# A change to a kernel

A Trainium2 kernel in raw Bass. Each change is traced through the code before it is run; then its result is given, and at the end why.

## The inputs

From the reference program:

~~~python
D_MODEL = 1024
BATCH = 1
SEQ = 128
DEPTH = 2
DEC_BATCH = 1
DEC_SEQ = 512
PAST_LEN = 128
GRID_W = 64
HEAD_DIM = 64
ROPE_BASE = 10000.0
Q_BLOCK = 128
NORM_EPS = 1e-6
NEG_INF = -1e30
DA_HEADS = 4
DA_QK = 32
DA_V = 2 * DA_QK
NA_HEADS = 4
NA_WIN_R = 8
NA_WIN_C = 16
NA_QCOLS = 16
NA_KCOLS = 2 * NA_WIN_C
SW_HEADS = 4
SW_KV_HEADS = 2
SW_WINDOW = 128
SW_BLOCK = SW_WINDOW
MLA_HEADS = 4
MLA_Q_RANK = 256
MLA_KV_RANK = 128
MLA_NOPE = 64
MLA_ROPE = 32
MLA_V = 64
N_BRANCH = 4
BRANCH_WIDTH = D_MODEL // 4
N_EXPERTS = 16
EC_CAPACITY = 2
D_EXPERT = 1024
IN_SIZES = (
    DA_HEADS * 2 * DA_QK, DA_HEADS * 2 * DA_QK, DA_HEADS * DA_V,
    NA_HEADS * HEAD_DIM, NA_HEADS * HEAD_DIM, NA_HEADS * HEAD_DIM,
    SW_HEADS * HEAD_DIM, SW_KV_HEADS * HEAD_DIM, SW_KV_HEADS * HEAD_DIM,
    MLA_Q_RANK, MLA_KV_RANK, MLA_ROPE,
)
IN_DIM = sum(IN_SIZES)
kernel_name = "hybrid_diffusion_prefix_step"
~~~

The reference program's inputs, by name, type and shape:

~~~text
x_prompt: float32 [1, 128, 1024]
x_sample: float32 [1, 512, 1024]
cache_diff_k: float32 [1, 2, 128, 4, 64]
cache_diff_v: float32 [1, 2, 128, 4, 64]
cache_na_k: float32 [1, 2, 128, 4, 64]
cache_na_v: float32 [1, 2, 128, 4, 64]
cache_swa_k: float32 [1, 2, 128, 2, 64]
cache_swa_v: float32 [1, 2, 128, 2, 64]
cache_mla_ckv: float32 [1, 2, 128, 128]
cache_mla_kpe: float32 [1, 2, 128, 32]
c: float32 [1, 1024]
c_ctx: float32 [1024]
w_mod: float32 [2, 1024, 6144]
b_mod: float32 [2, 6144]
g_norm1: float32 [2, 1024]
g_norm2: float32 [2, 1024]
w_in: float32 [2, 1024, 2464]
da_lambda: float32 [2, 4, 32]
da_subln: float32 [2, 64]
na_rpb: float32 [2, 4, 15, 31]
sw_sink: float32 [2, 4]
mla_q_norm: float32 [2, 256]
mla_w_uq: float32 [2, 256, 384]
mla_kv_norm: float32 [2, 128]
mla_w_ukv: float32 [2, 128, 512]
w_gate: float32 [2, 1024, 4096]
w_branch: float32 [2, 4, 256, 1024]
w_out: float32 [2, 1024, 1024]
w_router: float32 [2, 1024, 16]
w_e_gate: float32 [2, 16, 1024, 1024]
w_e_up: float32 [2, 16, 1024, 1024]
w_e_down: float32 [2, 16, 1024, 1024]
g_final: float32 [1024]
~~~

## The kernel

This version passes the check below. Parts that the changes do not touch are left out, as marked.

~~~python
import math
from contextlib import ExitStack
import numpy as np
import concourse.bass as bass
from concourse import mybir
F32 = mybir.dt.float32
F32R = mybir.dt.float32r
U32 = mybir.dt.uint32
ALU = mybir.AluOpType
ACT = mybir.ActivationFunctionType
AX = mybir.AxisListType
D, L, P = 1024, 2, 128
NS, NP = 512, 128
T = (NS + NP) // P
TS = NS // P
KD = D // P
# ... lines 17 to 20 left out
NE, DE, CAP_S, CAP_P = 16, 1024, 64, 16
# ... lines 22 to 28 left out
NQ = KD // KC
# ... lines 30 to 131 left out
    use, freed, full, at, before, last, open_at = {}, {}, {}, {}, {}, [None, None], None
# ... lines 133 to 183 left out
def hybrid_step(nc, x_prompt, x_sample, cache_diff_k, cache_diff_v, cache_na_k, cache_na_v, cache_swa_k,
# ... lines 185 to 191 left out
    with ctx:
        def sb(name, shape, dt=F32):
            return ctx.enter_context(nc.sbuf_tensor(name, shape, dt))
        def sem(name):
            return ctx.enter_context(nc.semaphore(name))
# ... lines 197 to 206 left out
        hT = [sb("hT_high", [P, KD, T * P], F32R), sb("hT_low", [P, KD, T * P], F32R)]
# ... lines 208 to 244 left out
        mergedT = hT
# ... lines 246 to 251 left out
        affT = sigr[0:NE, 1024:1024 + T * P]
        w_r = sigr[:, 1664:1792].rearrange("p (k n) -> p k n", k=KD)
        w_r2 = [over("w_r_high", [P, KD, NE], sig_at, 1792), over("w_r_low", [P, KD, NE], sig_at, 1920)]
# ... lines 255 to 257 left out
        xeT = [over("xeT_high", [P, 2, KD, CAP], U_at, 2048), over("xeT_low", [P, 2, KD, CAP], U_at, 3328)]
        hid = U[:, 4608:5632]
        hidT = [over("hidT_high", [P, KD, CAP], U_at, 5632), over("hidT_low", [P, KD, CAP], U_at, 6272)]
# ... lines 261 to 264 left out
        ident = sb("ident", [P, P])
# ... lines 266 to 269 left out
        rpad = sb("rpad", [HEADS * 15, 127])
        rraw = sb("rraw", [HEADS * 15, 31])
        modcol = sb("modcol", [P, L * 6 * KD * 2])
        amod = sb("amod", [P, L * 2 * KD * 2])
        gn_col = sb("gn_col", [P, L * 2, KD])
        cT = sb("cT", [P, 2, KD])
        csf = sb("csf", [P, KD, 2])
        csT = sb("csT", [P, KD, 4], F32R)
        bm = U[0:4, 0:2048].rearrange("p (b n) -> p b n", b=2)
        modrow = U[0:4, 2048:4096].rearrange("p (b n) -> p b n", b=2)
        modsum = U[0:2, 4096:5120]
        pair_sum = sb("pair_sum", [4, 2])
        st = sb("st", [P, 160])
        ss, var, sd, rstd = st[:, 0:5], st[:, 5:10], st[:, 10:15], st[:, 15:20]
        s10, v10, r10 = st[:, 20:30], st[:, 30:40], st[:, 40:50]
        s20, v20, r20 = st[:, 50:70], st[:, 70:90], st[:, 90:110]
        mx, negm, sm = st[:, 110:118], st[:, 118:126], st[:, 126:134]
        rinv, cmap, es = st[:, 134:142], st[:, 142:146], st[:, 154:158]
        lam, neglam = st[:, 148:150], st[:, 150:151]
        lg = sb("lg", [P, T, NE])
        lgs = sb("lgs", [P, 2, T])
        gateT = sb("gateT", [CAP, NE])
        idxT = sb("idxT", [CAP, NE], U32)
        gate_c = sb("gate_c", [CAP, 2])
        idx_s = sb("idx_s", [CAP, 2, 2], U32)
        idx_g = sb("idx_g", [CAP, 2, 2], U32)
        ps = [ctx.enter_context(nc.psum_tensor(f"bank{i}", [P, 1024], F32)) for i in range(4)]
        def bank(i, a=0, b=NW):
            return ps[i // 2][:, NW * (i % 2) + a:NW * (i % 2) + b]
        const_in = sem("const_in")
        ring_full = [sem(f"ring_full{i}") for i in range(RING)]
        ring_used = sem("ring_used")
        high_done, low_dve, low_pool = sem("high_done"), sem("low_dve"), sem("low_pool")
        small_in = sem("small_in")
        bm_full = [sem(f"bm_full{i}") for i in range(2)]
        cs_ready, bm_zero, pair_ready = sem("cs_ready"), sem("bm_zero"), sem("pair_ready")
        mod_row, mod_tr, mod_col = sem("mod_row"), sem("mod_tr"), sem("mod_col")
        mod_sum, mod_out = sem("mod_sum"), sem("mod_out")
        sum_ready = sem("sum_ready")
        amod_ready = sem("amod_ready")
        x_in = [sem(f"x_in{i}") for i in range(T)]
        mod_done = sem("mod_done")
        var_ready, sd_ready, xn_ready = sem("var_ready"), sem("sd_ready"), sem("xn_ready")
        norm_tr, norm_high, norm_low = sem("norm_tr"), sem("norm_high"), sem("norm_low")
        tile_full, tile_act, tile_dve = sem("tile_full"), sem("tile_act"), sem("tile_dve")
        c_var, c_sd, cn_ready = sem("c_var"), sem("c_sd"), sem("cn_ready")
        kpe_ready = sem("kpe_ready")
        rope_a, rope_c = sem("rope_a"), sem("rope_c")
        kv_out = {br: sem(f"kv_out_{br}") for br in "DABC"}
        x_out = sem("x_out")
        xn_out, y_done = ([sem(f"{n}{i}") for i in range(2)] for n in ("xn_out", "y_done"))
        ct_tr, ct_ev = sem("ct_tr"), sem("ct_ev")
        qm_full, qm_ready = sem("qm_full"), sem("qm_ready")
        vm_full, vm_ev = sem("vm_full"), sem("vm_ev")
        lam_z, lam_e, lam_ready = sem("lam_z"), sem("lam_e"), sem("lam_ready")
        s_full, s_max, p_ready, w_ready = sem("s_full"), sem("s_max"), sem("p_ready"), sem("w_ready")
        es_ready = sem("es_ready")
        t_full, t_act, t_dve = sem("t_full"), sem("t_act"), sem("t_dve")
        o_full, o_ev = sem("o_full"), sem("o_ev")
        pad_ready, pad_out = sem("pad_ready"), sem("pad_out")
        natab_in = [sem(f"natab_in{i}") for i in range(2)]
        on_var, on_sd, on_ready = sem("on_var"), sem("on_sd"), sem("on_ready")
        ot_high = sem("ot_high")
        g_add = sem("g_add")
# ... lines 334 to 339 stand in the diff
        xe_in = [sem(f"xe_in{i}") for i in range(2)]
        xe_tr, xe_mod, xe_high, xe_ready = sem("xe_tr"), sem("xe_mod"), sem("xe_high"), sem("xe_ready")
        wr_in = sem("wr_in")
        wr_high, wr_ready = sem("wr_high"), sem("wr_ready")
        silu_ready, hid_ready = sem("silu_ready"), sem("hid_ready")
        hid_tr, hidT_high, hidT_low = sem("hid_tr"), sem("hidT_high"), sem("hidT_low")
        y_ready, y_out, added = sem("y_ready"), sem("y_out"), sem("added")
        pe_held, pool_held = sem("pe_held"), sem("pool_held")
        dve_step, pool_step, exp_step = sem("dve_step"), sem("pool_step"), sem("exp_step")
        N_CONST = 6 + 2 * L
        N_SMALL = 17
        N_ADD = 6 * T
        BUF = 2
        def tok_in(l, m):
            if l == 0:
                return x_sample[0, m * P:(m + 1) * P, :] if m < TS else x_prompt[0]
            return x_dram[m * P:(m + 1) * P, :]
        def xt_of(q):
            return xt2 if q % 2 else xt1
        def xn_store(l, m):
            return 16 * ((3 if m % 2 == 0 else 2) * l + m // 2 + 1)
        def w_chunk(w, n0, width, kq):
            return w.rearrange("(k p) n -> p k n", p=P)[:, kq * KC:(kq + 1) * KC, n0:n0 + width]
        def three(out, lhs, rhs_high, rhs_low, start, stop):
            nc.tensor.matmul(out, lhs[0], rhs_high, start=start, stop=False)
            nc.tensor.matmul(out, lhs[0], rhs_low, start=False, stop=False)
            return nc.tensor.matmul(out, lhs[1], rhs_high, start=False, stop=stop)
        def bank_use(r, a=0, b=NW):
            return bank(5 + 2 * USE_BANK[r], a, b)
        def wait_full(eng, l, r):
            kind, n = FULL[r]
            if kind == "ring":
                eng.wait_ge(ring_used, chunk_no(l, n))
            else:
                eng.wait_ge(tile_full, N_USE["full"] * l + n)
        def k_src(br, b, kb):
            if br == "A":
                return c_ka[:, 128 * b:128 * b + 128] if kb == 0 else kvA[:, kb - 1, 128 * b:128 * b + 128]
            if br == "B":
                return c_kb[:, 128 * b:128 * b + 128] if kb == 0 else kvB[:, kb - 1, 128 * b:128 * b + 128]
            return c_kc[:, :] if kb == 0 else uC[:, kb - 1, 256:384]
        def v_src(un, kb):
            h = un["head"]
            if un["br"] == "D":
                return vmla[:, kb, 64 * h:64 * h + 64]
            if un["br"] == "C":
                h = h // 2
            cv, kv, off = {"A": (c_va, kvA, 256), "B": (c_vb, kvB, 256), "C": (c_vc, uC, 384)}[un["br"]]
            return cv[:, 64 * h:64 * h + 64] if kb == 0 else kv[:, kb - 1, off + 64 * h:off + 64 * h + 64]
        def gain_col(l, w, k, m):
            a = ((l * 2 + w) * KD + k) * 2 + (1 if m < TS else 0)
            return amod[:, a:a + 1]
        def shift_col(l, w, k, m):
            a = ((l * 6 + 3 * w) * KD + k) * 2 + (1 if m < TS else 0)
            return modcol[:, a:a + 1]
        block = ctx.enter_context(nc.Block())
        @block.sync
        def _(sp):
            sp.dma_start(ident[:, :], k_ident).then_inc(const_in, 16)
            with nc.allow_non_contiguous_dma("columns of small vectors"):
                sp.dma_start(cT[:, 0, :], c_ctx.rearrange("(k p) -> p k", p=P)).then_inc(const_in, 16)
                sp.dma_start(cT[:, 1, :], c[0].rearrange("(k p) -> p k", p=P)).then_inc(const_in, 16)
                for w, g in ((0, g_norm1), (1, g_norm2)):
                    for l in range(L):
# ... lines 404 to 411 left out
            for g in range(CH_MOD):
                q, k = divmod(g, KD)
# ... lines 414 to 418 left out
            for l in range(L):
                if l:
                    sp.wait_ge(lg_full, l)
# ... lines 422 to 464 left out
                def matrix(w, n, g, i):
                    for k in range(KD):
# ... lines 467 to 487 left out
        def _(pe):
            mm, tr = nc.tensor.matmul, nc.tensor.transpose
# ... lines 490 to 495 left out
            def turn4(dst, src, done):
                for k in range(4):
                    ins = tr(dst(k), src(k), ident[:, :])
# ... lines 499 to 502 left out
            def mod_rows(q):
                for k in range(KD):
                    g = KD * q + k
# ... lines 506 to 508 left out
                    for h in range(2):
# ... lines 510 to 512 left out
                        ins = mm(bank(b)[0:4, :], csT[:, k, :], high[:, g % HIGH, h, :], start=(k == 0), stop=(k == KD - 1))
# ... lines 514 to 516 left out
            def mod_tail(q):
                pe.wait_ge(mod_row, q + 1)
                if q % 3 < 2:
                    if MOD_COLS[q] >= 2:
                        pe.wait_ge(mod_col, MOD_COLS[q] - 1)
                    for b in range(KD):
# ... lines 523 to 538 left out
            for l in range(L):
                q1, q2 = 2 * l, 2 * l + 1
                def norm_turn(q, m, banks):
                    t = T * q + m
                    pe.wait_ge(xn_ready, t + 1)
                    if m >= 2:
                        pe.wait_ge(norm_low, 2 * (t - 1))
# ... lines 546 to 559 left out
                def dense(pc, m, kq):
# ... lines 561 to 568 left out
                    left = oT if kind == "B" else hT
                    n = CHUNKS_IN[pc] * KC
                    for k in range(KC):
                        kk = kq * KC + k
                        ins = three(bank_use(r, 0, w), [t[:, kk, m * P:(m + 1) * P] for t in left],
# ... lines 574 to 581 left out
                def ct(m):
# ... lines 583 to 590 left out
                    tr(bank(b, 2 * P, 3 * P), uD[:, m, 256:384] if m < T else c_ckv, ident[:, :])
                    if m < T:
                        for k in range(2):
                            tr(bank(b, k * P, (k + 1) * P), uD[:, m, k * P:(k + 1) * P], ident[:, :])
                    tr(bank(b, 3 * P, 4 * P)[0:DM_, :], uD[:, m, 320:416] if m < T else c_kpe, ident[:, :]).then_inc(ct_tr, 1)
# ... lines 596 to 603 left out
                for m in range(T):
                    if m < T - 1:
                        norm_turn(q1, m + 1, 0)
                    pe.wait_ge(norm_low, 2 * (T * q1 + m + 1))
# ... lines 608 to 624 left out
                def prep(bi, g):
# ... lines 626 to 639 left out
                    if g < 2:
                        for i, m in enumerate(range(4) if g == 0 else [4]):
                            n = DM_ if br == "D" else P
                            ins = tr(bank_use(r, i * P, (i + 1) * P)[0:n, :], O_SRC[br][:, m, n * b:n * (b + 1)], ident[:, :])
# ... lines 644 to 646 left out
                    else:
                        for i, kb in enumerate(range(4) if g == 2 else [4, 5]):
                            ins = tr(bank_use(r, i * P, (i + 1) * P), k_src(br, b, kb), ident[:, :])
# ... lines 650 to 664 left out
                def turn(ui):
# ... lines 666 to 675 left out
                    for i in range(len(un["kb"])):
                        dst = bank(4, i * P, (i + 1) * P) if i < 4 else bank(6, 0, P)
                        ins = tr(dst, prob[:, un["passes"][0] % 4, i * P:(i + 1) * P], ident[:, :])
# ... lines 679 to 688 left out
                    ins.then_inc(o_full, 1)
                def turn_o(br, i):
                    r, ms = USE["oT", br, i], OT_M[i]
                    bank_free(r)
                    pe.wait_ge(o_ev, N_UNIT * l + LAST_OF[br] + 1)
                    if br == "A":
                        pe.wait_ge(on_ready, T * l + ms[-1] + 1)
                    for k in range(2):
                        for j, m in enumerate(ms):
                            at = (k * len(ms) + j) * P
                            ins = tr(bank_use(r, at, at + P), O_SRC[br][:, m, k * P:(k + 1) * P], ident[:, :])
                    ins.then_inc(tile_full, 1)
                def between(work):
                    for what, *x in work:
                        if what == "dense":
                            dense(*x)
                        elif what == "prep":
                            prep(*x)
                        elif what == "oT":
                            turn_o(*x)
                for g in range(4):
                    prep(0, g)
                for ui in range(N_UNIT + 2):
                    if ui < N_UNIT:
                        scores(ui)
                    between(AT[ui][0])
                    if 1 <= ui <= N_UNIT:
                        turn(ui - 1)
                    between(AT[ui][1])
                    if ui >= 2:
                        values(ui - 2)
                    between(AT[ui][2])
                between(TAIL)
                for m in range(T):
                    pe.wait_ge(g_add, N_ADD * l + 5 * T + m + 1)
                    if m >= 2:
                        pe.wait_ge(mt_low, 2 * (T * l + m - 1))
                    for half in range(2):
                        turn4(lambda k: bank(2 * (m % 2) + half, k * P, (k + 1) * P),
                              lambda k: merged[:, m, (4 * half + k) * P:(4 * half + k + 1) * P], mt_tr)
                def w_out_tile(half, m):
                    r = T * half + m
                    if half == 0:
                        pe.wait_ge(mt_low, 2 * (T * l + m + 1))
                    if r >= 4 + T:
                        pe.wait_ge(x_new, T * l + r - 3 - T)
                    elif r >= 4:
                        pe.wait_ge(wo_half, T * l + r - 3)
                    for kq in range(NQ):
                        g = chunk_no(l, CH_OUT + NQ * half + kq)
                        if m == 0:
                            split_done(g)
                        for k in range(KC):
                            kk = kq * KC + k
                            ins = three(bank(4 + r % 4), [t[:, kk, m * P:(m + 1) * P] for t in mergedT],
                                        high[:, g % HIGH, k, :], low[:, g % RING, k, :], kk == 0, kk == KD - 1)
                        if m == T - 1:
                            ins.then_inc(ring_used, 1)
                    if m < T - 1:
                        ins.then_inc(wo_full, 1)
                for m in range(T):
                    w_out_tile(0, m)
                for m in range(T):
# ... lines 752 to 766 stand in the diff
                ins.then_inc(affT_tr, 1)
                pe.wait_ge(top_ready, l + 1)
                tr(bank(3, 0, NE)[0:CAP, :], top_v[:, :], ident[0:NE, 0:NE])
                tr(bank(3, NE, 2 * NE)[0:CAP, :], top_f[:, :], ident[0:NE, 0:NE]).then_inc(topT_tr, 1)
                def rows_turn(b, fills):
                    pe.wait_ge(xe_in[b], fills)
                    for half in range(2):
                        for k in range(4):
                            kk = 4 * half + k
                            ins = tr(bank(6 + half, k * CAP, (k + 1) * CAP), xe[0:CAP, b, kk * P:(kk + 1) * P], ident[0:CAP, 0:CAP])
                        ins.then_inc(xe_tr, 1)
                pe.wait_ge(topT_ready, l + 1)
                rows_turn(0, 16 * (NE // 2 * l + 1))
                g0 = chunk_no(l, CH_DENSE)
                def matrix(g, i, first, stat, before=()):
                    for k in range(KD):
                        for at, step in before:
                            if at == k:
                                step()
                        split_done(g + k, i)
                        for half in range(2):
                            ins = three(bank(first + half)[0:CAP, :], stat(k), high[:, (g + k) % HIGH, half, :],
                                        low[:, (g + k) % RING, half, :], k == 0, k == KD - 1)
                        ins.then_inc(ring_used, 1)
                def expert(e, i, last=False):
                    g = g0 + CH_GATE0 + e * CH_EXP
                    n_exp = i * 2 + (NE * l + e)
                    def turn_next():
                        rows_turn(1 - e, i * 16 + 16 * (NE // 2 * l + (1 if e == 0 else 2)))
                    def turn_hid():
                        for half in range(2):
                            pe.wait_ge(hid_ready, n_exp * 2 + (half + 1 + BUF))
                            for k in range(4):
                                kk = 4 * half + k
                                ins = tr(bank(6 + half, k * CAP, (k + 1) * CAP), hid[0:CAP, kk * P:(kk + 1) * P], ident[0:CAP, 0:CAP])
                            ins.then_inc(hid_tr, 1)
                    def silu_read(half):
                        return lambda: pe.wait_ge(silu_ready, n_exp * 2 + (half + 1))
                    def hid_in(half):
                        return lambda: pe.wait_ge(hidT_low, n_exp * 2 + (half + 1))
                    rows_of = lambda b: lambda kk: [t[:, b, kk, :] for t in xeT]
                    matrix(g, i, 2, rows_of(e), [] if last else [(2, turn_next)])
                    if not last:
                        pe.wait_ge(xe_ready, n_exp * 2 + 4)
                        matrix(g + 2 * NQ, i, 0, rows_of(1 - e), [(0, silu_read(1)), (NQ, turn_hid)])
                    else:
                        turn_hid()
                    pe.wait_ge(y_ready, n_exp + 1)
                    matrix(g + (2 if last else 4) * NQ, i, 4, lambda kk: [t[:, kk, :] for t in hidT], [(0, hid_in(0)), (4, hid_in(1))])
                pe.wait_ge(xe_ready, 2 * NE * l + 2)
                matrix(g0, 0, 0, lambda kk: [t[:, 0, kk, :] for t in xeT])
                with pe.Fori(0, LOOPED) as i:
                    expert(0, i)
                    expert(1, i)
                expert(0, LOOPED)
                expert(1, LOOPED, last=True)
        @block.scalar
        def _(act):
            A = nc.scalar.activation
            def split_high(g, i=None, w=None):
                if i is None:
                    act.wait_ge(ring_full[g % RING], 16 * (g // RING + 1))
                    if g >= HIGH:
                        act.wait_ge(ring_used, g - HIGH + 1)
# ... lines 831 to 834 left out
                A(high[:, g % HIGH, :, 0:w], ring[:, g % RING, :, 0:w], ACT.Copy).then_inc(high_done, 1)
            def high_part(dst, src, done):
                return A(dst, src.rearrange("p (k n) -> p k n", k=4), ACT.Copy).then_inc(done, 1)
# ... lines 838 to 841 left out
            A(csT[:, :, 0:2], csf[:, :, :], ACT.Copy).then_inc(cs_ready, 1)
# ... lines 843 to 849 left out
            for q in range(L * 6):
# ... lines 851 to 854 left out
                for k in range(KD):
                    split_high(KD * q + k + HIGH)
# ... lines 857 to 862 left out
            for l in range(L):
                q1, q2 = 2 * l, 2 * l + 1
# ... lines 865 to 868 left out
                def modulate(q, m, banks):
                    t = T * q + m
                    for half in range(2):
# ... lines 872 to 879 left out
                        high_part(hT[0][:, 4 * half:4 * half + 4, m * P:(m + 1) * P], bank(b), norm_high)
                def tile_out(pc, m):
# ... lines 882 to 884 left out
                    if kind == "W":
# ... lines 886 to 888 left out
                        A({"D": uD, "Aq": qA, "Akv": kvA, "Bq": qB, "Bkv": kvB, "C": uC}[name][:, m, :], bank_use(r, 0, w),
                          ACT.Copy).then_inc(tile_act, 1)
# ... lines 891 to 905 left out
                def ct_out(m):
# ... lines 907 to 909 left out
                    if m < T:
                        A(cqT[:, :, m * P:(m + 1) * P], bank(b, 0, 2 * P).rearrange("p (k n) -> p k n", k=2), ACT.Copy)
                    A(ckvT[:, at:at + P], bank(b, 2 * P, 3 * P), ACT.Copy)
                    for z in range(2):
                        ins = A(kT[NOPE:DM_, z, at:at + P], bank(b, 3 * P, 4 * P)[NOPE:DM_, :], ACT.Copy)
# ... lines 915 to 933 left out
                for z in range(3):
                    act.wait_ge(vm_full, 3 * l + z + 1)
                    A(vmla[:, 2 * z:2 * z + 2, :], bank(z).rearrange("p (k n) -> p k n", k=2), ACT.Copy).then_inc(vm_ev, 1)
                act.wait_ge(lam_z, l + 1)
                A(lam, lam, ACT.Exp).then_inc(lam_e, 1)
                def prep_out(bi, g):
                    br, b = BLOCKS[bi]
                    z, r = bi % 2, USE["prep", bi, g]
                    wait_full(act, l, r)
                    a, e = ((0, 512), (512, 640), (0, 512), (512, 768))[g]
                    n = e - a
                    if g < 2:
                        rows_n = DM_ if br == "D" else P
                        ins = A(qT[0:rows_n, z, a:e], bank_use(r, 0, n)[0:rows_n, :], ACT.Copy)
                    elif br == "C":
                        A(kT[0:64, z, a:e], bank_use(r, 0, n)[64 * b:64 * b + 64, :], ACT.Copy)
                        ins = A(kT[64:128, z, a:e], bank_use(r, 0, n)[64 * b:64 * b + 64, :], ACT.Copy)
                    else:
                        rows_n = NOPE if br == "D" else P
                        ins = A(kT[0:rows_n, z, a:e], bank_use(r, 0, n)[0:rows_n, :], ACT.Copy)
                    ins.then_inc(tile_act, 1)
                def turn_o_high(br, i):
                    r, ms = USE["oT", br, i], OT_M[i]
                    wait_full(act, l, r)
                    A(oT[0][:, :, ms[0] * P:(ms[-1] + 1) * P], bank_use(r, 0, 2 * len(ms) * P).rearrange("p (k n) -> p k n", k=2),
                      ACT.Copy).then_inc(ot_high, 1)
                def between(work):
                    for what, *x in work:
                        if what == "dense":
                            dense(*x)
                        elif what == "prep":
                            prep_out(*x)
                        elif what == "oT":
                            turn_o_high(*x)
                        elif x[0] == 2:
                            act.wait_ge(on_var, l + 1)
                            A(r20, v20, ACT.Sqrt).then_inc(on_sd, 1)
                for g in range(4):
                    prep_out(0, g)
                for ui in range(N_UNIT + 2):
                    if ui < N_UNIT:
                        un = UNITS[ui]
                        w = len(un["kb"]) * P
                        for p in un["passes"]:
                            act.wait_ge(s_max, N_PASS * l + p + 1)
                            if p >= 4:
                                act.wait_ge(t_full, N_UNIT * l + UNIT_OF[p - 4] + 1)
                            A(prob[:, p % 4, 0:w], ps[p % 2][:, 0:w], ACT.Exp, bias=negm[:, p % 8:p % 8 + 1],
                              scale=SCALE[un["br"]], accum_out=sm[:, p % 8:p % 8 + 1]).then_inc(p_ready, 1)
                        if un["br"] == "C":
                            p, h = un["passes"][0], un["head"]
                            A(es[:, ui % 4:ui % 4 + 1], sink_b[:, h:h + 1], ACT.Exp, bias=negm[:, p % 8:p % 8 + 1],
                              scale=SCALE["C"]).then_inc(es_ready, 1)
                    between(AT[ui][0])
                    if 1 <= ui <= N_UNIT:
                        v = ui - 1
                        w = min(len(UNITS[v]["kb"]), 4) * P
                        act.wait_ge(t_full, N_UNIT * l + v + 1)
                        if v >= 2:
                            act.wait_ge(o_full, N_UNIT * l + v - 1)
                        A(probT[:, v % 2, 0:w], bank(4, 0, w), ACT.Copy).then_inc(t_act, 1)
                    between(AT[ui][1])
                    between(AT[ui][2])
                between(TAIL)
                for m in range(T):
                    for half in range(2):
                        act.wait_ge(mt_tr, 2 * (T * l + m) + half + 1)
                        A(mergedT[0][:, 4 * half:4 * half + 4, m * P:(m + 1) * P],
                          bank(2 * (m % 2) + half).rearrange("p (k n) -> p k n", k=4), ACT.Identity, scale=0.5).then_inc(mt_high, 1)
                act.wait_ge(wr_in, 16 * (l + 1))
# ... lines 1004 to 1014 stand in the diff
                A(lg[:, :, :], lg[:, :, :], ACT.Exp).then_inc(lg_exp, 1)
                g0 = chunk_no(l, CH_DENSE)
                def rows_high(b, mods):
                    for half in range(2):
                        act.wait_ge(xe_mod, mods + (half + 1))
                        high_part(xeT[0][:, b, 4 * half:4 * half + 4, :], bank(6 + half, 0, 4 * CAP), xe_high)
                def silu(half, n, used):
                    act.wait_ge(ring_used, used)
                    act.wait_ge(hid_ready, n * 2 + BUF)
                    A(sil[0:CAP, half, :], bank(half)[0:CAP, :], ACT.Silu).then_inc(silu_ready, 1)
                def expert(e, i, last=False):
                    n_exp = i * 2 + (NE * l + e)
                    for j in range((4 if last else 6) * NQ):
                        g = g0 + CH_GATE0 + e * CH_EXP + j
                        if j == 4 and not last:
                            rows_high(1 - e, n_exp * 2 + 2)
                        if j == 4 * NQ and not last:
                            for half in range(2):
                                silu(half, n_exp + 1, i * (2 * CH_EXP) + g)
                        if j == (2 * NQ if last else 3 * NQ + 1):
                            for half in range(2):
                                act.wait_ge(hid_tr, n_exp * 2 + (half + 1))
                                high_part(hidT[0][:, 4 * half:4 * half + 4, :], bank(6 + half, 0, 4 * CAP), hidT_high)
                        split_high(g + HIGH, i, NEXT_W if last and l + 1 < L and j >= 4 * NQ - HIGH else NW)
                rows_high(0, 2 * NE * l)
                for j in range(CH_GATE0):
                    split_high(g0 + j + HIGH)
                for half in range(2):
                    silu(half, NE * l, g0 + CH_GATE0)
                with act.Fori(0, LOOPED) as i:
                    expert(0, i)
                    expert(1, i)
                expert(0, LOOPED)
                expert(1, LOOPED, last=True)
            for m in range(T):
                act.wait_ge(var_ready, T * 2 * L + m + 1)
                A(sd[:, m:m + 1], var[:, m:m + 1], ACT.Sqrt).then_inc(sd_ready, 1)
        @block.vector
        def _(dve):
            V = nc.vector
            steps = [0]
            def then(ins):
                steps[0] += 1
                ins.then_inc(dve_step, 1)
                dve.wait_ge(dve_step, steps[0])
            def split_low(g):
                if by_pool(g):
                    return
                dve.wait_ge(high_done, g + 1)
                w = width_of(g)
                V.tensor_tensor(low[:, g % RING, :, 0:w], ring[:, g % RING, :, 0:w], high[:, g % HIGH, :, 0:w].bitcast(F32),
                                ALU.subtract).then_inc(low_dve, 1)
            def low_part(dst, src, top, done):
                V.tensor_tensor(dst, src.rearrange("p (k n) -> p k n", k=4), top.bitcast(F32), ALU.subtract).then_inc(done, 1)
            def backwards(ap):
                dims = [list(d) for d in ap.ap]
                step, n = dims[-1]
                return bass.AP(ap.tensor, ap.offset + step * (n - 1), dims[:-1] + [[-step, n]])
            def rope_tile(X, cos, sin, tmp, heads, q):
                t = tmp.rearrange("p (h a j q) -> p h a j q", h=heads, a=2, j=2)
                for j in range(2):
                    s = sin.rearrange("p (o a j q) -> p o a j q", o=1, a=2, j=2)[:, :, :, j, :].broadcast_to([P, heads, 2, q])
                    then(V.tensor_tensor(t[:, :, :, j, :], X[:, :, :, 1 - j, :], s, ALU.mult))
# ... lines 1078 to 1086 left out
            V.tensor_tensor(pair_sum[:, :], ident[0:4, 0:2], ident[0:4, 2:4], ALU.add).then_inc(pair_ready, 1)
            dve.wait_ge(cs_ready, 3)
            V.tensor_tensor(csT[:, :, 2:4], csf[:, :, :], csT[:, :, 0:2].bitcast(F32), ALU.subtract).then_inc(cs_ready, 1)
            def mod_evac(q):
                dve.wait_ge(ring_used, KD * (q + 1))
# ... lines 1092 to 1113 left out
            for q in range(L * 6):
                for k in range(KD):
                    split_low(KD * q + k + HIGH)
# ... lines 1117 to 1121 left out
            for l in range(L):
                for w in range(2):
                    a = (l * 6 + 1 + 3 * w) * KD * 2
                    V.scalar_tensor_tensor(
                        out=amod[:, (l * 2 + w) * KD * 2:(l * 2 + w + 1) * KD * 2].rearrange("p (k g) -> p k g", g=2),
                        in0=modcol[:, a:a + KD * 2].rearrange("p (k g) -> p k g", g=2), scalar=1.0,
                        in1=gn_col[:, l * 2 + w, :].rearrange("p (k o) -> p k o", o=1).broadcast_to([P, KD, 2]),
# ... lines 1129 to 1148 left out
            def norm_lows(q, m, banks):
                t = T * q + m
                for half in range(2):
                    ks = slice(4 * half, 4 * half + 4)
                    dve.wait_ge(norm_high, 2 * t + half + 1)
                    low_part(hT[1][:, ks, m * P:(m + 1) * P], bank(banks + 2 * (m % 2) + half), hT[0][:, ks, m * P:(m + 1) * P], norm_low)
            for l in range(L):
                q1, q2 = 2 * l, 2 * l + 1
# ... lines 1157 to 1289 left out
                                V.tensor_scalar(negm[:, c8:c8 + 1], mx[:, c8:c8 + 1], sink_b[:, h:h + 1], -SCALE[br], ALU.max, ALU.mult).then_inc(s_max, 1)
                            else:
                                V.tensor_scalar(negm[:, c8:c8 + 1], mx[:, c8:c8 + 1], -SCALE[br], None, ALU.mult).then_inc(s_max, 1)
                    between(AT[ui][0])
                    if 1 <= ui <= N_UNIT:
                        v = ui - 1
                        if len(UNITS[v]["kb"]) > 4:
                            dve.wait_ge(t_full, N_UNIT * l + v + 1)
                            if v >= 2:
                                dve.wait_ge(o_full, N_UNIT * l + v - 1)
                            V.tensor_copy(probT[:, v % 2, 4 * P:5 * P], bank(6, 0, P)).then_inc(t_dve, 1)
                    between(AT[ui][1])
                    if ui >= 2:
                        v = ui - 2
                        un = UNITS[v]
                        p, r = un["passes"][0] % 8, v % 8
                        dve.wait_ge(p_ready, N_PASS * l + un["passes"][-1] + 1)
                        if un["br"] == "C":
                            dve.wait_ge(es_ready, N_C * l + C_BEFORE[v] + 1)
                            then(V.tensor_tensor(sm[:, p:p + 1], sm[:, p:p + 1], es[:, v % 4:v % 4 + 1], ALU.add))
                        then(V.reciprocal(rinv[:, r:r + 1], sm[:, p:p + 1]))
                        dve.wait_ge(o_full, N_UNIT * l + v + 1)
                        V.tensor_scalar(O_SRC[un["br"]][:, un["m"], HD * un["head"]:HD * (un["head"] + 1)], bank(6, P, P + HD),
                                        rinv[:, r:r + 1], None, ALU.mult).then_inc(o_ev, 1)
                    between(AT[ui][2])
                between(TAIL)
                for c in LOWS_END:
                    split_low(chunk_no(l, c))
                for m in range(T):
                    for half in range(2):
                        ks = slice(4 * half, 4 * half + 4)
                        dve.wait_ge(mt_high, 2 * (T * l + m) + half + 1)
                        V.scalar_tensor_tensor(out=mergedT[1][:, ks, m * P:(m + 1) * P],
                                               in0=bank(2 * (m % 2) + half).rearrange("p (k n) -> p k n", k=4), scalar=0.5,
                                               in1=mergedT[0][:, ks, m * P:(m + 1) * P].bitcast(F32),
                                               op0=ALU.mult, op1=ALU.subtract).then_inc(mt_low, 1)
                dve.wait_ge(wr_high, l + 1)
                V.tensor_tensor(w_r2[1][:, :, :], w_r, w_r2[0][:, :, :].bitcast(F32), ALU.subtract).then_inc(wr_ready, 1)
                def residual(half, m, g):
                    cols = slice(half * NW, (half + 1) * NW)
                    if m < T - 1:
                        dve.wait_ge(wo_full, (T - 1) * (2 * l + half) + m + 1)
                    else:
                        dve.wait_ge(ring_used, g + 1)
                    dve.wait_ge(x_in[m], 16 * (q2 + 1))
                    then(V.tensor_tensor(sq[:, 0:NW], bank(4 + (T * half + m) % 4), gate1_b[:, 1 if m < TS else 0, cols], ALU.mult))
                    ins = V.tensor_tensor(xt2[:, m, cols], xt2[:, m, cols], sq[:, 0:NW], ALU.add)
                    if half:
                        ins.then_inc(x_new, 1)
                        dve.wait_ge(x_new, T * l + m + 1)
                    else:
                        ins.then_inc(wo_half, 1)
                        dve.wait_ge(wo_half, T * l + m + 1)
                dve.wait_ge(gate1_in, 32 * (l + 1))
                for m in range(T):
                    residual(0, m, chunk_no(l, CH_OUT + NQ - 1))
                for c in range(CH_OUT, CH_OUT + NQ):
                    split_low(chunk_no(l, c) + HIGH)
                for m in range(T + 1):
                    if m < T:
                        residual(1, m, chunk_no(l, CH_DENSE - 1))
                        stats(q2, m)
                    if m >= 1:
                        norm_lows(q2, m - 1, 0)
# ... lines 1354 to 1360 stand in the diff
                dve.wait_ge(lg_exp, l + 1)
                then(V.tensor_reduce(lgs[:, 1, :], lg[:, :, :], AX.X, ALU.add))
                then(V.reciprocal(lgs[:, 1, :], lgs[:, 1, :]))
                V.tensor_tensor(lg[:, :, :], lg[:, :, :], col(1), ALU.mult).then_inc(aff_ready, 1)
                dve.wait_ge(affT_tr, l + 1)
                then(V.tensor_copy(affT[:, 0:NS], bank(1)[0:NE, :]))
                then(V.tensor_copy(affT[:, NS:NS + NP], bank(2, 0, NP)[0:NE, :]))
                for a, n, r0, rounds in ((0, NS, 0, CAP_S // 8), (NS, NP, CAP_S, CAP_P // 8)):
                    for r in range(rounds):
                        v8 = slice(r0 + 8 * r, r0 + 8 * r + 8)
                        src = affT[:, a:a + n]
                        then(V.max(top_v[:, v8], src))
                        then(V.max_index(top_i[:, v8], top_v[:, v8], src))
                        if r < rounds - 1:
                            then(V.match_replace(src, top_v[:, v8], src, -1.0))
                then(V.tensor_copy(top_f[:, 0:CAP_S], top_i[:, 0:CAP_S]))
                V.tensor_scalar(top_f[:, CAP_S:CAP], top_i[:, CAP_S:CAP], float(NS), None, ALU.add).then_inc(top_ready, 1)
                dve.wait_ge(topT_tr, l + 1)
                then(V.tensor_copy(gateT[:, 0:NE], bank(3, 0, NE)[0:CAP, :]))
                V.tensor_copy(idxT[:, 0:NE], bank(3, NE, 2 * NE)[0:CAP, :]).then_inc(topT_ready, 1)
                dve.wait_ge(topT_ready, l + 1)
                for b in range(2):
                    V.tensor_copy(idx_g[:, b, 0:1], idxT[:, b:b + 1]).then_inc(idx_ready, 1)
                def exp_then(ins, count):
                    ins.then_inc(exp_step, 1)
                    dve.wait_ge(exp_step, count)
                def rows_mod(b, turned, base):
                    for half in range(2):
                        dve.wait_ge(xe_tr, turned + (half + 1))
                        ks = slice(4 * half, 4 * half + 4)
                        views = []
                        for g, c0, c1 in ((1, 0, CAP_S), (0, CAP_S, CAP)):
                            def wide(t, o):
                                return t[:, o:o + 2 * KD].rearrange("p (k g) -> p k g", g=2)[:, ks, g:g + 1].broadcast_to([P, 4, c1 - c0])
                            views.append((bank(6 + half, 0, 4 * CAP).rearrange("p (k n) -> p k n", k=4)[:, :, c0:c1],
                                          wide(amod, (l * 2 + 1) * KD * 2), wide(modcol, (l * 6 + 3) * KD * 2)))
                        (s0, a0, h0), (s1, a1, h1) = views
                        V.tensor_tensor(s0, s0, a0, ALU.mult)
                        exp_then(V.tensor_tensor(s1, s1, a1, ALU.mult), base + (half + 1))
                        V.tensor_tensor(s0, s0, h0, ALU.add)
                        V.tensor_tensor(s1, s1, h1, ALU.add).then_inc(xe_mod, 1)
                def rows_low(b, highs):
                    for half in range(2):
                        ks = slice(4 * half, 4 * half + 4)
                        dve.wait_ge(xe_high, highs + (half + 1))
                        low_part(xeT[1][:, b, ks, :], bank(6 + half, 0, 4 * CAP), xeT[0][:, b, ks, :], xe_ready)
                def y_half(half, e, used):
                    dve.wait_ge(ring_used, used)
                    return V.scalar_tensor_tensor(out=ybuf[0:CAP, e, half * NW:(half + 1) * NW], in0=bank(4 + half)[0:CAP, :],
                                                  scalar=gate_c[:, e:e + 1], in1=gate2_b[0:CAP, half * NW:(half + 1) * NW],
                                                  op0=ALU.mult, op1=ALU.mult)
                g0 = chunk_no(l, CH_DENSE)
                def expert(e, i, last=False, gather=True):
                    n_exp = i * 2 + (NE * l + e)
                    down = (2 if last else 4) * NQ
                    for j in range(down + 2 * NQ):
                        g = g0 + CH_GATE0 + e * CH_EXP + j
                        if j == 3 and not last:
                            rows_mod(1 - e, n_exp * 2 + 2, n_exp * 2 + 2)
                        if j == 5 and not last:
                            rows_low(1 - e, n_exp * 2 + 2)
                        if j == 2 * NQ:
                            dve.wait_ge(ring_used, i * (2 * CH_EXP) + g)
# ... lines 1424 to 1459 left out
        def _(pool):
# ... lines 1461 to 1478 left out
            for l in range(L):
                q1, q2 = 2 * l, 2 * l + 1
# ... lines 1481 to 1559 left out
                for m in range(T):
                    pool.wait_ge(x_new, T * l + m + 1)
                    pool.dma_start(x_dram[m * P:(m + 1) * P, :], xt2[:, m, :]).then_inc(x_out, 16)
                    pool.wait_ge(xn_ready, T * q2 + m + 1)
# ... lines 1564 to 1643 left out
    return np.eye(P, dtype=np.float32), rope, np.ascontiguousarray(np.concatenate([na, na], axis=0)[:, ::-1]), sw
# ... lines 1645 to 1659 left out
~~~

## The check

Each version is built for the chip and then run in the instruction-level simulator with its race detector on. The run must end, and the outputs must be finite and agree with the reference within bounds. A version can fail by a data race, a semaphore race, a deadlock, NaN or inf, wrong values, a read of memory that it has not written, or a refusal by the build. The simulator fills memory that was never written with NaN and refuses most reads of bytes that still belong to an earlier tile.

## Change 1, to the kernel above

~~~diff
--- before.py
+++ after.py
@@ -334,6 +334,7 @@
         mt_tr, mt_high, mt_low = sem("mt_tr"), sem("mt_high"), sem("mt_low")
         wo_full, wo_half, x_new = sem("wo_full"), sem("wo_half"), sem("x_new")
         gate1_in, gate2_in, gfin_in = sem("gate1_in"), sem("gate2_in"), sem("gfin_in")
+        lgT_full, lgT_ev = sem("lgT_full"), sem("lgT_ev")
         lg_full, lg_sub, lg_exp, aff_ready = sem("lg_full"), sem("lg_sub"), sem("lg_exp"), sem("aff_ready")
         affT_tr, top_ready, topT_tr, topT_ready = sem("affT_tr"), sem("top_ready"), sem("topT_tr"), sem("topT_ready")
         idx_ready, gate_set = sem("idx_ready"), sem("gate_set")
@@ -752,15 +753,21 @@
                     w_out_tile(1, m)
                     if m >= 2:
                         norm_turn(q2, m - 2, 0)
+                def turn_logits(m):
+                    pe.wait_ge(lgT_ev, T * l + m + 1)
+                    return tr(bank(4, NE * m, NE * (m + 1)), affT[:, m * P:(m + 1) * P], ident[0:NE, 0:NE])
                 pe.wait_ge(wr_ready, l + 1)
                 for m in range(T):
+                    pe.wait_ge(norm_low, 2 * (T * q2 + m + 1))
+                    for k in range(KD):
+                        ins = three(bank(6 + m % 2, 0, P)[0:NE, :], [t[:, k, :] for t in w_r2], hT[0][:, k, m * P:(m + 1) * P],
+                                    hT[1][:, k, m * P:(m + 1) * P], k == 0, k == KD - 1)
+                    ins.then_inc(lgT_full, 1)
                     if m + 3 < T:
                         norm_turn(q2, m + 3, 0)
-                    pe.wait_ge(norm_low, 2 * (T * q2 + m + 1))
-                    for k in range(KD):
-                        ins = three(bank(6, NE * m, NE * (m + 1)), [t[:, k, m * P:(m + 1) * P] for t in hT],
-                                    w_r2[0][:, k, :], w_r2[1][:, k, :], k == 0, k == KD - 1)
-                ins.then_inc(lg_full, 1)
+                    if m:
+                        turn_logits(m - 1)
+                turn_logits(T - 1).then_inc(lg_full, 1)
                 pe.wait_ge(aff_ready, l + 1)
                 for m in range(T):
                     ins = tr(bank(1 + m // 4, (m % 4) * P, (m % 4 + 1) * P)[0:NE, :], lg[:, m, :], ident[:, :])
@@ -1004,11 +1011,17 @@
                 A(w_r2[0][:, :, :], w_r, ACT.Copy).then_inc(wr_high, 1)
                 for c in range(CH_OUT, CH_OUT + NQ):
                     split_high(chunk_no(l, c) + HIGH)
+                def logits_out(m):
+                    act.wait_ge(lgT_full, T * l + m + 1)
+                    A(affT[:, m * P:(m + 1) * P], bank(6 + m % 2, 0, P)[0:NE, :], ACT.Copy).then_inc(lgT_ev, 1)
                 std(q2, 0)
                 for m in range(T):
                     if m + 1 < T:
                         std(q2, m + 1)
                     modulate(q2, m, 0)
+                    if m:
+                        logits_out(m - 1)
+                logits_out(T - 1)
                 for c in range(CH_OUT + NQ, CH_DENSE):
                     split_high(chunk_no(l, c) + HIGH)
                 act.wait_ge(lg_sub, l + 1)
@@ -1354,7 +1367,7 @@
                 for c in range(CH_OUT + NQ, CH_DENSE):
                     split_low(chunk_no(l, c) + HIGH)
                 dve.wait_ge(lg_full, l + 1)
-                z = bank(6, 0, T * NE).rearrange("p (m e) -> p m e", m=T)
+                z = bank(4, 0, T * NE).rearrange("p (m e) -> p m e", m=T)
                 col = lambda i: lgs[:, i, :].rearrange("p (m o) -> p m o", o=1).broadcast_to([P, T, NE])
                 then(V.tensor_reduce(lgs[:, 0, :], z, AX.X, ALU.max))
                 V.tensor_tensor(lg[:, :, :], z, col(0), ALU.subtract).then_inc(lg_sub, 1)
~~~

### Trace

1. Hunks, in order.
 - Semaphores: `lgT_full` and `lgT_ev` are added.
 - PE: the logits product is swapped, with stationary `w_r2[...][:, k, :]` and moving `hT[...]`, output [16, 128] in `bank(6 + m % 2)`. The norm wait and product now come before `norm_turn(q2, m + 3, 0)`. `turn_logits` transposes `affT` slices into bank 4, columns 16m to 16m+16. `lg_full` moves to the last transpose.
 - ACT: `logits_out(m)` copies bank 6 or 7 into `affT[:, 128m:128m+128]`, one tile behind `modulate`.
 - DVE: `z` is read from bank 4 instead of bank 6.

2. Shapes. T=5, P=128, NE=16, KD=8. `three(out, lhs, rhs_high, rhs_low, ...)` multiplies lhs[0] by rhs_high, lhs[0] by rhs_low and lhs[1] by rhs_high. Here that is w_high·h_high, w_high·h_low and w_low·h_high, the same three terms as before. Stationary [128,16] and moving [128,128] give [16,128] with K=128. Both operands are F32R in SBUF as before. The output is 128 fp32, inside one bank. `start` is true only in the first matmul of k=0, so each tile's group clears its bank once.

3. Transpose shapes. The input is `affT[:, m*P:(m+1)*P]`, [16,128] on partitions 0 to 15, with `ident[0:NE, 0:NE]`, giving [128,16]. Columns 0 to 79 of bank 4 are filled by m=0..4, and `z` views 80 columns as (m e), which matches. Does each later transpose damage the earlier columns? Per the Trainium skill's PSUM page, clearing affects written bits, not data, and nothing accumulates across these disjoint columns. All 80 columns are written before `lg_full`.

4. ACT operands. The PSUM source is `bank(...)[0:NE, :]`, [16,128]; the destination is SBUF [16,128] at partition 0. The old code used `affT` as an fp32 DVE destination. An ACT copy from PSUM to SBUF is legal.

5. Banks 6 and 7: earlier owners. `w_out_tile` writes `bank(4 + r % 4)`. In half 1, r=5,6,7,8,9 use banks 5,6,7,4,5. Bank 6 is last read by `residual(1, 1)`, bank 7 by `residual(1, 2)`, and bank 4 by `residual(1, 3)`. Product m=0 waits `norm_low >= 2*(5*q2+1)`. DVE emits those increments in its loop trip m=1, after `residual(1, 1)` and its `x_new` wait. Product m=1 waits for `norm_lows(1)`, issued after `residual(1, 2)`. Both banks are free.

6. Bank 4: is `turn_logits(0)` too early? Its own wait is only `lgT_ev >= 5l+1`, and norm_low for tile 1 covers residual 2, not residual 3. In PE trip m=1, however, `if m + 3 < T: norm_turn(q2, m + 3, 0)` runs first with 4 < 5. It waits `xn_ready >= T*q2+5`. The body that increments `xn_ready` is left out, but tile 4's normalised rows depend on `stats(q2, 4)`, which DVE issues after `residual(1, 4)`. DVE had already waited on `x_new` for tile 3. Therefore the bank 4 read is complete and the transpose follows it.

7. Reuse of banks 6 and 7. Product 2 overwrites bank 6. PE trip 1 ended with `turn_logits(0)`, which waited for ACT's evacuation of tile 0. Product 3 follows `turn_logits(1)`, and product 4 follows `turn_logits(2)`. While ACT reads one of these banks, PE writes the other or banks 0 to 4, so no collision arises there.

8. Counts. `lgT_full` and `lgT_ev` each rise 5 times a layer, by 1, from one engine. Layer 0 waits 1..5 and layer 1 waits 6..10, as `T * l + m + 1` says. `lg_full` still rises once per layer, so its consumers' values `l + 1` and SP's `l` hold.

9. Deadlock, first trips. ACT does std(0), std(1), modulate(0), std(2), modulate(1), logits_out(0). PE reaches product 0 after norm_turn(0), (1) and (2). norm_turn(2) needs xn 2, which needs std(2), and that precedes `logits_out(0)`. It also needs norm_low tile 0, supplied by DVE trip 1 after modulate(0). Product 0 can run and ACT proceeds.

10. Deadlock, middle. PE next does norm_turn(3), needing std(3) and norm_low tile 1. ACT issues std(3) after logits_out(0), which needs only product 0, already issued ahead of norm_turn(3). This is why the moved order matters. Had norm_turn(3) stayed ahead of product 0, logits_out(0) would have blocked std(3). ACT then does modulate(2) and logits_out(1); product 1 needs norm_low tile 1, which is present. norm_turn(4) needs std(4), which follows logits_out(1), which needs product 1, again already issued. No cycle.

11. Deadlock, last. Product 2 needs norm_lows(2), fed by modulate(2). ACT does std(4), modulate(3), logits_out(2), and then modulate(4), logits_out(3), logits_out(4). Product 3 needs norm_lows(3), whose modulate(3) precedes logits_out(2). Product 4 needs modulate(4), which precedes logits_out(3). PE's final `turn_logits(4)` waits 5, supplied by logits_out(4). ACT's `split_high` calls afterwards feed chunks which PE needs only later.

12. The `affT` bytes. Are the earlier contents of `sigr` columns 1024 to 1663 dead? `affT` is now written earlier. Its name and the visible neighbours (`w_r` at 1664, `w_r2` at 1792 and 1920) do not overlap it. If the gate products are the old readers, PE waited for all `g_add` values up to `N_ADD*l + 6T` before the last `mt_tr`, and ACT waited for that `mt_tr`. Other overlays in the left-out lines cannot be checked. Layer 0's DVE top-k reads of `affT` precede `top_ready`, hence all of layer 1.

13. `affT` later in the same layer. PE reads slices after `lgT_ev`. DVE rewrites `affT` only after `affT_tr`, which PE increments after its transposes and `aff_ready`. Reads before writes are ordered, and slices of different m are disjoint.

14. Later bank users. The affinity transposes go to banks 1 and 2 after norm_low tile 4 and `aff_ready`. `rows_turn` takes banks 6 and 7 after `turn_logits(4)` saw every evacuation. Bank 4 is next written by `matrix(..., 4, ...)`, after `aff_ready`, which follows both `z` reads. `w_r2` is covered by `wr_ready`, itself behind `wr_high`.

15. Weighing. No fault appears in the printed lines. The riskiest access is `turn_logits(0)` into bank 4 against `residual(1, 3)`, closed by the preceding `norm_turn(q2, 4, 0)` wait on `xn_ready`. The remaining doubt is an unseen occupant of the `affT` columns during the second norm. The forecast is a pass.

Verdict before the run: it passes the check (chance of passing: 88 in 100).

### Result

The version passed the check. It also gave the right result on a Trainium2 chip.

## Why change 1 passed

A near version deadlocked:

~~~text
DeadlockException: Deadlock detected!
simulate(): machine quiescent with 18 timeline(s) still parked — deadlock:
  core 0 I-14221: parked on SemWait { wait: SyncWait { sync_type: semaphore, id: 193, ant_name: Some("lgT_full"), wait_mode: sem_ge_imm, wait_value: Some(1), wait_reg: None }, receive_overhead_ns: 8 }
  core 0 I-18741: parked on SemWait { wait: SyncWait { sync_type: semaphore, id: 133, ant_name: Some("sd_ready"), wait_mode: sem_ge_imm, wait_value: Some(9), wait_reg: None }, receive_overhead_ns: 7 }
[cut]
~~~

From that version to this one:

~~~diff
--- before.py
+++ after.py
@@ -759,6 +759,4 @@
                 pe.wait_ge(wr_ready, l + 1)
                 for m in range(T):
-                    if m + 3 < T:
-                        norm_turn(q2, m + 3, 0)
                     pe.wait_ge(norm_low, 2 * (T * q2 + m + 1))
                     for k in range(KD):
@@ -766,4 +764,6 @@
                                     hT[1][:, k, m * P:(m + 1) * P], k == 0, k == KD - 1)
                     ins.then_inc(lgT_full, 1)
+                    if m + 3 < T:
+                        norm_turn(q2, m + 3, 0)
                     if m:
                         turn_logits(m - 1)
~~~

The easiest place to break is the loop between ACT and PE in the second norm. ACT issues `std(q2, 2)`, `modulate(q2, 1, 0)`, then `logits_out(0)`, and only after that `std(q2, 3)`. `logits_out(0)` waits `lgT_full >= 1` in layer 0. In this version PE issues tile 0's product and `ins.then_inc(lgT_full, 1)` before `norm_turn(q2, m + 3, 0)`, so ACT gets past that wait and supplies the square root of tile 3.

The near version had `norm_turn(q2, 3, 0)` first. It waits `xn_ready >= 9` (t = 5·1 + 3). That needs tile 3's square root, which ACT issues only after `logits_out(0)`, which needs the product behind PE's wait. The message prints two sides: `lgT_full` wait 1 is ACT at `logits_out(0)`, and `sd_ready` wait 9 is tile 3 of q2 = 1, likely DVE inside `stats(q2, 3)`. PE's own wait is in the cut part. The rule is in the code: each engine meets its waits in program order, so a cycle of such waits never clears. The same order serves tile 4: product 1 precedes `norm_turn(q2, 4, 0)`, whose `xn_ready >= 10` also keeps `turn_logits(0)` off bank 4 until `residual(1, 3)` has read it.

The trace in hindsight. The forecast was right. Step 10 decided it: it named the cycle that the near version ran into, with the moved product as the break. Step 6 rested on the left-out body that increments `xn_ready`, and step 12 on left-out readers of the `affT` columns, conditionally worded. The pass settles both doubts for the simulator's race detector and value check; the separate chip run gave the right result but does not by itself prove that every access is ordered.

To carry over. When an in-order engine gains a wait on another engine's product in the middle of a software pipeline, list both engines' issue order for the first trips and check that the product stands ahead of any wait that needs the first engine's next tile.
